# A change to a kernel

A Trainium2 kernel in raw Bass. Each change is traced through the code before it is run; then its result is given, and at the end why.

## The inputs

From the reference program:

~~~python
D_MODEL = 2048
BATCH = 1
SEQ = 256
DEPTH = 2
GRID_W = 64
CTX_LEN = 256
D_MIX = D_MODEL
D_CONV = D_MIX // 4
D_ATTN = D_MIX // 2
D_POOL = D_MIX // 4
N_HEADS = 8
V_DIM = D_ATTN // N_HEADS
QK_DIM = V_DIM // 2
ATTN_SCALE = QK_DIM ** -0.5
Q_BLOCK = 128
CONV_W = 3
POOL_WINDOWS = (2, 4, 8, 16)
N_POOL_GROUPS = 4
POOL_GROUP = D_POOL // N_POOL_GROUPS
ROPE_THETA = 10000.0
LN_EPS = 1e-5
RMS_EPS = 1e-5
DEEPNORM_ALPHA = (2 * DEPTH) ** 0.25
DEEPNORM_BETA = (8 * DEPTH) ** -0.25
SPLIT_SIZES = (D_CONV, D_CONV, D_CONV, D_CONV, D_ATTN, D_ATTN, D_ATTN, D_ATTN, D_POOL, D_POOL)
SPLIT_POINTS = tuple(int(s) for s in np.cumsum(SPLIT_SIZES)[:-1])
D_IN = sum(SPLIT_SIZES)
ATT_K_OFF = 4 * D_CONV + D_ATTN
ATT_V_END = 4 * D_CONV + 3 * D_ATTN
DEPTH_2 = 1
HEAD_DIM = 128
N_HEADS_MOBA = D_MODEL // (2 * HEAD_DIM)
N_HEADS_FOX = D_MODEL // (2 * HEAD_DIM)
MOBA_WIDTH = N_HEADS_MOBA * HEAD_DIM
FOX_WIDTH = N_HEADS_FOX * HEAD_DIM
MOBA_BLOCK = 256
MOBA_TOPK = 3
def setup_inputs(seed=0):
    out = dict(first_inputs(seed))
    for name, value in second_inputs(seed + 1).items():
        if name != "x":
            out[name + "_2"] = value
    return out
def setup_inputs(seed=0):
    import zlib
    import numpy as np
    out = dict(_drawn_inputs(seed))
    spreads = {}
    factors = {'ctx': 2.933,
     'b_mod': 5.718,
     'lam_q1': 8.0,
     'lam_k1': 8.0,
     'lam_q2': 8.0,
     'lam_k2': 8.0,
     'subln_g': 8.0,
     'pool_scale': 8.0,
     'norm_mix_g_2': 5.645,
     'norm_mlp_g_2': 3.241,
     'norm_final_g_2': 2.764}
    for name, (base, spread) in spreads.items():
        noise = np.random.default_rng([zlib.crc32(name.encode()), seed]).standard_normal(out[name].shape)
        drawn = base * np.exp(spread * noise) if base else spread * noise
        out[name] = __import__('jax').numpy.asarray(drawn.astype(out[name].dtype))
    for name, factor in factors.items():
        out[name] = (out[name] * factor).astype(out[name].dtype)
    return out
~~~

## The kernel

This version passes the check below. Parts that the changes do not touch are left out, as marked.

~~~python
import math
from contextlib import ExitStack
import numpy as np
import concourse.bass as bass
from concourse import mybir
F32 = mybir.dt.float32
F32R = mybir.dt.float32r
ALU = mybir.AluOpType
ACT = mybir.ActivationFunctionType
AX = mybir.AxisListType.X
P = 128
D = 2048
TOK = 256
WIDE = 2 * TOK
KT = D // P
LAYERS = 2
HEADS = 8
QK = 64
ALPHA = (2 * LAYERS) ** 0.25
# ... lines 20 to 30 left out
RAW_SLOTS = 4
SPLIT_SLOTS = 4
NMOD = 3 * D // P
# ... lines 34 to 41 left out
W_OUT0 = W_IN0 + 60
W_IN1 = W_OUT0 + 16
W_OUT1 = W_IN1 + 56
# ... lines 45 to 73 left out
    first, last = mods_before(turn), mods_before(turn + 1) - 1
# ... lines 75 to 81 left out
VEC_COLS = {}
# ... lines 83 to 91 left out
        self.engine, self.own, self.base, self.count, self.last = engine, own, 0, 0, None
    def inc_own(self, instruction):
        instruction.then_inc(self.own, 1)
        self.count += 1
        self.last = (self.own, self.base + self.count)
    def inc(self, instruction, semaphore, value):
        instruction.then_inc(semaphore, 1)
        self.last = (semaphore, value)
# ... lines 100 to 104 left out
        self.last = (self.own, self.base)
# ... lines 106 to 109 left out
        self.last = (self.own, self.base + self.count)
class Unit:
    def __init__(self, first, i=0, per=0, j=0):
        self.exact = (first, i, per, j)
        start = first + j
        assert per % RAW_SLOTS == 0 and (per == 0 or start >= AHEAD)
        self.fixed = start if per == 0 else None
        self.number = start + per * i
        place = weight_place(start)
        self.slot = place % RAW_SLOTS
        self.wave = place // RAW_SLOTS + per // RAW_SLOTS * i
        self.parity = start % 2
        self.bank = 0 if start < PAIRS else start % 2
        self.back = 1 if start <= PAIRS else 2
        self.taken = taken_before(start) + per * i
    def ahead(self, n):
        first, i, per, j = self.exact
        return Unit(first, i, per, j + n)
    def taken_as(self, number):
        self.taken = number
        return self
    def early(self, n):
        return self.fixed is not None and self.fixed < n
def two_blocks(nc, stream, tokens, cond, vectors, lam_in, pool_w, w_forget, rope, squares, tables, final_gain, out):
    ctx = ExitStack()
    with ctx:
# ... lines 136 to 154 left out
        res = place("res", [KT, WIDE])
# ... lines 156 to 181 left out
        mod = place("mod", [LAYERS * NMOD, 2])
# ... lines 183 to 187 left out
        tiny = place("tiny", [64])
# ... lines 189 to 199 left out
        eps_ln, eps_rms, one = (tiny[:, 8 + n:9 + n] for n in range(3))
# ... lines 201 to 221 left out
        x_res = [work[:, 2, :], work[:, 3, :]]
# ... lines 223 to 265 left out
        banks = [ctx.enter_context(nc.psum_tensor(f"bank{n}", [P, WIDE], F32)) for n in range(8)]
        gemm_bank, att = banks[0:2], banks[2:8]
# ... lines 268 to 287 left out
        half_used = sem("half_used")
        z_full = sem("z_full")
        z_used = sem("z_used")
# ... lines 291 to 315 left out
        xres_in = [sem(f"xres_in{n}") for n in range(2)]
# ... lines 317 to 365 left out
        act_own, dve_own, pool_own = sem("act_own"), sem("dve_own"), sem("pool_own")
# ... lines 367 to 376 left out
        SLOTS = len(IN_SLOTS)
# ... lines 378 to 386 left out
        def _(sp):
            def load(place, slot):
                sp.dma_start(raw[:, slot, :], stream[place]).then_inc(raw_full[slot], 16)
# ... lines 390 to 394 left out
            for place in range(PLACES + RAW_SLOTS):
                before = place - RAW_SLOTS
                if before in mod_at and mod_at[before] >= GATED:
                    sp.wait_ge(gate_used, mod_at[before] - GATED + 1)
# ... lines 399 to 406 left out
                elif before in mod_at:
                    sp.wait_ge(mod_mm, mod_at[before] + 1)
                elif before in weight_at:
                    sp.wait_ge(lo_done, 2 * weight_at[before] + 2)
# ... lines 411 to 436 left out
        def _(pool):
            own = InOrder(pool, pool_own)
            own.inc_own(pool.memset(pad_a[:], 0.0))
            def windows(l, g):
# ... lines 441 to 445 left out
                pool.wait_ge(z_used, Unit(W_IN[l] + V_UNITS[l] + SLOTS * g + 3).taken + 1)
# ... lines 447 to 502 left out
            for b in range(2):
                if b == 0:
                    pool.wait_ge(z_used, taken_before(W_OUT0))
                    pool.wait_ge(o_full, HEADS)
                pool.dma_start(x_res[b], tokens[:, b, :]).then_inc(xres_in[b], 16)
            with pool.Fori(0, KT // 2 - 1) as i:
                for b in range(2):
                    pool.wait_ge(z_used, taken_before(W_OUT0) + 2 * i + b + 1)
                    pool.dma_start(x_res[b], tokens[:, 2 * i + b + 2, :]).then_inc(xres_in[b], 16)
# ... lines 512 to 519 left out
        def _(act):
# ... lines 521 to 524 left out
            def round_half(unit, g):
                if g == 0:
                    act.wait_ge(raw_full[unit.slot], 16 * (unit.wave + 1))
                if not unit.early(2):
                    act.wait_ge(half_used, 2 * unit.number + g + 1 - SPLIT_SLOTS)
# ... lines 530 to 532 left out
            def take(unit, gain=None):
                act.wait_ge(half_used, 2 * unit.number + 2)
                if unit.fixed == PAIRS + 1:
                    act.wait_ge(mod_done, TURNS)
                elif not unit.early(V_UNITS[0] + 1):
                    act.wait_ge(z_used, unit.taken + 1 - unit.back)
# ... lines 539 to 541 left out
                else:
                    for s in range(2):
                        cols = slice(TOK * s, TOK * (s + 1))
# ... lines 545 to 547 left out
            def split(unit):
                round_half(unit, 0)
                round_half(unit, 1)
            def take_v(l, group, rows, used):
                act.wait_ge(half_used, used)
                for t in rows:
# ... lines 554 to 556 left out
                    else:
                        for n in range(2):
                            last = act.activation(v_heads(l, 4 + 2 * n, 2, t),
                                                  bank[:, TOK * n:TOK * (n + 1)].rearrange("p (h d) -> p h d", h=2), ACT.Copy)
                    own.inc(last, v_out, 8 * l + 4 * group + t + 1)
            def values(l):
                first = W_IN[l]
                if l == 0:
                    split(Unit(8))
                    take_v(0, 0, range(4), 16)
                    split(Unit(9))
                    take_v(0, 1, range(3), 16)
                    for n in range(10, 14):
                        split(Unit(n))
                    take_v(0, 1, range(3, 4), 24)
                    return
                split(Unit(first + 4))
                take_v(1, 0, range(4), 2 * first + 8)
                for n in range(5, 9):
                    split(Unit(first + n))
                split(Unit(first + 9))
                take_v(1, 1, range(4), 2 * first + 16)
            def slot(unit, gate=None, wide=True, after=None, last=False, gain=None, between=None, late=False, chain=None,
                     target=None):
                if not (last or between and late):
                    round_half(unit.ahead(2), 0)
                take(unit, gain)
                if chain:
                    chain()
                if between:
                    between()
                if gate is not None:
                    if wide:
                        own.wait_own()
                    else:
                        act.wait_ge(z_sum, gate - 16 + 1)
                    t = WIDE if wide else TOK
                    own.inc(act.activation(se[:, 0:t] if target is None else target, z[:, unit.bank, 0:t], ACT.Tanh, scale=0.5),
                               se_full, gate + 1)
                if not (last or between):
                    round_half(unit.ahead(2), 1)
                if after:
                    after()
            def take_mod(turn, b, row):
                act.wait_ge(mod_mm, mods_before(turn + 1))
                t = 2 * P if turn < KT else WIDE
                own.inc(act.activation(z[:, row, 0:t], gemm_bank[b][:, 0:t], ACT.Copy), modz_full, turn + 1)
            def round_even(k):
# ... lines 605 to 607 left out
                for s in range(2):
                    cols = slice(TOK * s, TOK * (s + 1))
                    last = act.activation(h_tmp[0][:, cols], res[:, k, cols], ACT.Identity,
                                          scale=mod[:, KT + k, s:s + 1], bias=mod[:, k, s:s + 1])
                own.inc_own(last)
                own.wait_own()
                act.activation(x[:, k, 0, :], h_tmp[0], ACT.Copy).then_inc(xhi_done, 1)
            act.wait_ge(cond_in, 16)
            act.activation(cond_e[:], cond_sb[:], ACT.Exp, scale=-1.0).then_inc(cond_exp, 1)
            for k in range(KT):
                take_mod(k, 0, 0)
                if k % 2 == 0:
                    if k:
                        split(Unit(k // 2))
                    act.wait_ge(mod_done, k + 1)
                    round_even(k)
                    if k == 0:
                        split(Unit(0))
                else:
                    act.wait_ge(h_odd, k // 2 + 1)
                    act.activation(x[:, k, 0, :], h_tmp[1], ACT.Copy).then_inc(xhi_done, 1)
            values(0)
            act.wait_ge(lam_sum, 1)
            for l in range(LAYERS):
                last = act.activation(tiny[:, 4 * l:4 * l + 2], tiny[:, 4 * l:4 * l + 2], ACT.Exp)
# ... lines 633 to 642 left out
            def late_tile(k):
                act.activation(x_late[:, k, 0, :], res[:, LATE[k], TOK:WIDE], ACT.Copy).then_inc(xhi_done, 1)
            def last_tiles(unit):
                act.wait_ge(ot_used, 8 + 7)
                late_tile(12)
                act.wait_ge(z_used, unit.taken)
                late_tile(13)
                act.wait_ge(z_used, unit.taken + 1)
                late_tile(14)
                round_half(unit.ahead(2), 1)
                act.wait_ge(ot_used, 8 + 8)
                late_tile(15)
            def layer_in(l):
                n_tiles = 4 if l == 0 else 2
                for unit, s, kind, p, half, wide in in_slots(l):
# ... lines 658 to 662 left out
                    def chain():
                        if kind in ("cu", "cg"):
                            n = 3 if l == 0 else 2
                            head = 2 * p + int(kind == "cg")
                            for c in range(n):
                                act.wait_ge(t_done, t_banks(l, head) + c + 1)
                                own.inc(act.activation(a_t[:, c, :], att[c][:, :], ACT.Copy),
# ... lines 670 to 681 left out
                    def after():
                        if kind in ("q", "k"):
# ... lines 684 to 686 left out
                            if l == 0:
                                act.activation((context_q if kind == "q" else context_k)[:], z[:, unit.bank, TOK:WIDE], ACT.Copy)
                            own.inc(act.activation(rounded, z[:, unit.bank, 0:TOK if kind == "q" else WIDE], ACT.Copy),
# ... lines 690 to 694 left out
                        if l == 0 and p == 3 and s in (8, 10):
                            y_tile(wide_tile(int(s == 10)), int(s == 10), slice(0, WIDE))
                        if l == 1 and p == 3 and 7 <= s <= 10:
                            if s == 7:
                                act.wait_ge(ot_used, 8 + 6)
                                act.wait_ge(z_used, unit.taken - 7)
# ... lines 701 to 705 left out
                    def rest_of_operand():
                        if l == 1:
                            round_half(unit.ahead(2), 0)
                            last_tiles(unit)
                            return
                        act.wait_ge(lo_done, 2 * W_OUT0 + 1)
                        for k in range(WIDE_FIRST, KT):
                            if k == 13:
                                act.wait_ge(y_all, 1)
                            y_tile(wide_tile(k), k, slice(0, WIDE))
                        round_half(unit.ahead(2), 1)
                    slot(unit, gate=gate, wide=wide, after=after, chain=chain if early else None,
                         between=rest_of_operand if p == 3 and s == SLOTS - 1 else None, late=l == 1)
            def rough_rsqrt(t, eps, n, variance, ready, value):
                act.activation(tiny[:, 61:62], one, ACT.Ln)
# ... lines 721 to 724 left out
            def square(l, k, b, unit=None):
# ... lines 726 to 728 left out
                else:
                    act.wait_ge(z_used, unit.taken + 1)
                if not isinstance(k, int):
                    act.wait_ge(csq_used, 16 * l + k - (1 if l else 0))
                elif l or k >= 2:
                    act.wait_ge(csq_used, 16 * l + k - 1)
                act.activation(squared[b][:, 0:t], res[:, k, 0:t], ACT.Square).then_inc(csq_full, 1)
            def plain_out(begin, turns):
                with act.Fori(0, turns) as i:
                    own.enter_loop(i, 0)
                    for j in range(4):
                        slot(Unit(begin, i, 4, j))
                    own.leave_loop(turns)
            def layer_out(l):
# ... lines 743 to 749 stand in the diff
                square(l, KT - 1, 1)
                if l == 0:
                    act.wait_ge(gate_sum, 1)
                    act.wait_ge(z_used, taken_before(W_IN1))
                    own.inc(act.activation(z[:, 1, :], gemm_bank[0][:, :], ACT.Copy), modz_full, TURNS + 1)
                for k in range(KT):
                    act.wait_ge(scaled, 16 * l + k + 1)
                    if l == 0:
                        h = work[:, k % 4, :]
                        if k >= 4:
                            act.wait_ge(x_full, 32 + k - 3)
                        for s in range(2):
                            cols = slice(TOK * s, TOK * (s + 1))
                            last = act.activation(h[:, cols], res[:, k, cols], ACT.Identity,
                                                  scale=mod[:, NMOD + KT + k, s:s + 1], bias=mod[:, NMOD + k, s:s + 1])
                        own.inc_own(last)
                        own.wait_own()
                        act.activation(x[:, k, 0, :], h, ACT.Copy).then_inc(xhi_done, 1)
                        if k == 7:
                            split(Unit(W_IN1 + 2))
                        if k == 12:
                            split(Unit(W_IN1 + 3))
                    else:
# ... lines 773 to 775 left out
                        act.activation(xs[:, k, 0, :], r, ACT.Copy, scale=vcol("norm_mix_g", k)).then_inc(xhi_done, 1)
# ... lines 777 to 779 left out
                        if k % 2 and k >= 7:
                            split(Unit(W_IN2 + 2 + (k - 7) // 2))
                if l == 1:
                    split(Unit(W_IN2 + 7))
            def y_tile(target, k, cols):
                act.activation(target[:, 0, 0:cols.stop - cols.start], res[:, k, cols], ACT.Copy).then_inc(xhi_done, 1)
# ... lines 786 to 794 left out
            act.activation(wf_hi[:], wf_raw[:], ACT.Copy).then_inc(f_hi, 1)
            norm(1, TOK)
            rough_rsqrt(TOK, eps_rms, 2, att[1], sq_used, KT + 1)
            split(Unit(W_IN2 + 8))
# ... lines 799 to 801 left out
            own.inc(act.activation(gate_rows, gate_rows, ACT.Ln, bias=one[0:HEADS, :]), f_exp, 1)
            def take_v2(group):
                act.wait_ge(half_used, 2 * (W_IN2 + (7 if group < 2 else 4 * group + 3)) + 2)
                for t in range(2):
                    own.inc(act.activation(res[:, 4 * group:4 * group + 4, TOK + P * t:TOK + P * (t + 1)],
                                              v2_banks[group][t][:, :].rearrange("p (h d) -> p h d", h=4), ACT.Copy,
                                              scale=mix_rms[:, t:t + 1]), v_out, 16 + 2 * group + t + 1)
            split(Unit(W_IN2 + 9))
# ... lines 810 to 812 left out
            for n in range(10, 14):
                split(Unit(W_IN2 + n))
            take_v2(2)
            for n in range(14, 18):
                split(Unit(W_IN2 + n))
# ... lines 818 to 827 left out
            for p in range(HEADS):
                for s, kind in enumerate(IN2_SLOTS):
                    unit = Unit(W_IN2 + V_UNITS2 + SLOTS2 * p + s)
                    def after():
                        if kind in ("ga0", "gb0"):
                            c = int(kind == "gb0")
                            act.wait_ge(t_done, TBANKS1 + 2 * p + c + 1)
                            own.inc(act.activation(a_t[:, c, 0:3 * P], att[2][:, 0:3 * P], ACT.Copy),
# ... lines 836 to 839 left out
                        if p == HEADS - 1 and k is not None:
                            y_tile(proj_tile(k), k, slice(TOK, WIDE))
                    def rest_of_operand():
                        act.wait_ge(lo_done, 2 * W_PROJ)
                        for k in range(PROJ_FIRST, KT):
                            if k == KT - 1:
                                act.wait_ge(y_all, 2)
                            y_tile(proj_tile(k), k, slice(TOK, WIDE))
                        round_half(unit.ahead(2), 1)
                    gate = 32 + 4 * p + s - 4 if s >= 4 else None
                    target = gates[:, KT * int(kind[1] == "b") + 2 * p + s % 2, :] if s >= 4 else None
                    slot(unit, gate=gate, wide=False, after=after, target=target,
                         between=rest_of_operand if p == HEADS - 1 and kind == "gb1" else None)
            with act.Fori(0, 4) as i:
                own.enter_loop(i, 0)
                for j in range(4):
                    unit = Unit(W_PROJ, i, 4, j)
                    round_half(unit.ahead(2), 0)
                    act.wait_ge(half_used, 2 * unit.number + 2)
                    act.wait_ge(z_used, unit.taken - 1)
                    act.activation(z_b[:, j % 2, :], att[j % 2][:, :], ACT.Copy, scale=0.5)
                    own.inc(act.activation(z[:, j % 2, :], gemm_bank[j % 2][:, :], ACT.Copy, scale=0.5),
                               z_full, unit.taken + 1)
                    round_half(unit.ahead(2), 1)
                    act.wait_ge(z_used, unit.taken + 1)
                    act.activation(out2_x[:, 0, 4 * i + j, :], res[:, 4 * i + j, TOK:WIDE], ACT.Copy).then_inc(xhi_done, 1)
                own.leave_loop(4)
            with act.Fori(0, 4) as i:
                own.enter_loop(i, 0)
                for j in range(4):
                    unit = Unit(W_OUT2, i, 4, j)
                    k = 4 * i + j
                    def after():
                        act.wait_ge(h_full, k + 1)
                        act.activation(mlp_x[:, k, 0, :], h_tmp[j % 2][:, 0:TOK], ACT.Copy).then_inc(xhi_done, 1)
                        square(2, k, j % 2, unit)
                    slot(unit, after=after)
                own.leave_loop(4)
            rough_rsqrt(TOK, eps_rms, 3, att[1], ms_done, 1)
            def up(first, c):
                with act.Fori(0, 4) as i:
                    own.enter_loop(i, 0)
                    for j in range(4):
                        unit = Unit(first, i, 4, j).taken_as(taken_before(W_MLP) + 16 * c + 4 * i + j)
                        k = 4 * i + j
                        def after():
                            act.wait_ge(h_full, 16 + 16 * c + k + 1)
                            act.activation(hidden[:, k, 0, :], h_tmp[0][:, 0:TOK], ACT.Copy).then_inc(xhi_done, 1)
                            if c == 0 and j % 2:
                                m = 2 * i + j // 2
                                act.wait_ge(turned, m + 1)
                                act.activation(res[:, bass.ds(m, 2, step=8), TOK:WIDE], halves(att[4 + j // 2][:, :]), ACT.Copy)\
                                   .then_inc(turned_in, 1)
                        slot(unit, after=after)
                    own.leave_loop(4)
            def split_ahead(unit):
                round_half(unit.ahead(2), 0)
                round_half(unit.ahead(2), 1)
# ... lines 898 to 904 left out
            def scale_out(t, pieces, full):
                act.wait_ge(token_done, t + 1)
                for n in pieces:
                    act.activation(by_token(t, n), by_token(t, n), ACT.Copy, scale=token_rstd[:, t:t + 1])\
# ... lines 909 to 933 left out
        def _(dve):
# ... lines 935 to 937 left out
            def ts(o, a, s1, op0, s2=None, op1=None):
                if op1 is None:
                    own.inc_own(dve.tensor_scalar(o, a, s1, None, op0))
                else:
                    own.inc_own(dve.tensor_scalar(o, a, s1, s2, op0, op1))
            def stt(o, a, s, b, op0, op1):
                own.inc_own(dve.scalar_tensor_tensor(out=o, in0=a, scalar=s, in1=b, op0=op0, op1=op1))
            def fence():
                own.inc_own(dve.memset(tiny[:, 60:61], 0.0))
                own.wait_own()
            def announce(semaphore, value):
                fence()
                own.inc(dve.memset(tiny[:, 62:63], 0.0), semaphore, value)
                own.wait_own()
            def rest_half(unit, g):
                dve.wait_ge(hi_done, 2 * unit.number + g + 1)
                n = 2 * unit.parity + g
# ... lines 955 to 968 stand in the diff
                    after()
                if not (last or between or apart):
                    rest_half(unit.ahead(2), 1)
                if tail:
                    tail()
            def stt_i(o, a, s, b, op0, op1):
                return dve.scalar_tensor_tensor(out=o, in0=a, scalar=s, in1=b, op0=op0, op1=op1)
            dve.memset(conv_in[:], 0.0)
            dve.memset(eps_ln, LN_EPS)
            dve.memset(eps_rms, RMS_EPS)
            dve.memset(cond_x[:], 0.0)
            own.inc_own(dve.memset(gate_ones[:], 0.0))
            own.wait_own()
            own.inc_own(dve.memset(gate_ones[:, 2 * (SHARE - 1):2 * SHARE - 1], 1.0))
            own.inc_own(dve.memset(one, 1.0))
            dve.wait_ge(cond_exp, 1)
            ts(cond_e[:], cond_e[:], 1.0, ALU.add)
# ... lines 986 to 993 left out
            for l in range(LAYERS):
                scales = VEC_COLS["b_mod"] + NMOD * l + KT
                ts(vec[:, scales:scales + KT], vec[:, scales:scales + KT], 1.0, ALU.add)
            halved = vec[:, VEC_COLS["pool_scale"]:VEC_COLS["pool_scale"] + 4 * LAYERS]
            ts(halved, halved, 0.5, ALU.mult)
            own.wait_own()
            def gate_products(k):
                place, group, q = mod_place(GATED + k), k // 4, k % 4
                dve.wait_ge(raw_full[place % RAW_SLOTS], 16 * (place // RAW_SLOTS + 1))
                for j in range(4):
# ... lines 1004 to 1007 left out
                    else:
                        own.wait_own()
                        last = stt_i(gate_acc[group], w, c, gate_acc[group], ALU.mult, ALU.add)
# ... lines 1011 to 1015 left out
            def share_products(d):
# ... lines 1017 to 1021 left out
                for s in range(2):
                    for j in range(4):
                        if s or j:
                            own.wait_own()
                        last = dve.scalar_tensor_tensor(out=z[:, 1, :], in0=raw[:, place % RAW_SLOTS, WIDE * j:WIDE * (j + 1)],
# ... lines 1027 to 1034 left out
                for s in range(2):
                    target = mod[:, m:m + 4, s]
                    start = vec[:, VEC_COLS["b_mod"] + m:VEC_COLS["b_mod"] + m + 4] if q == 0 else target
                    tt(target, part[:, :, s], start, ALU.add)
            def modulation(turn, b, places):
                dve.wait_ge(mod_sum, turn + 1)
                sums_at = gemm_bank[b][:, 0:8 * SHARE].rearrange("p (c g s) -> p g c s", c=4, s=2)
                for m, first, n, c, width in places:
                    for s in range(2):
                        target = mod[:, m:m + width * n, s].rearrange("p (g c) -> p g c", g=n)
                        bias = vec[:, VEC_COLS["b_mod"] + m:VEC_COLS["b_mod"] + m + width * n]
                        last = dve.tensor_tensor(target, sums_at[:, first:first + n, c:c + width, s],
# ... lines 1047 to 1058 left out
            def split(unit):
                rest_half(unit, 0)
                rest_half(unit, 1)
            def values(l):
                for n in range(W_IN[l] + 4 if l else 8, W_IN[l] + V_UNITS[l] + 2):
                    split(Unit(n))
            for k in range(KT):
                if k and k % 2 == 0:
                    split(Unit(k // 2))
                modulation(k, 0, [(k, 0, 1, 0, 1), (KT + k, 0, 1, 1, 1)])
                if k % 2:
# ... lines 1070 to 1073 left out
                    for s in range(2):
                        cols = slice(TOK * s, TOK * (s + 1))
                        last = dve.tensor_scalar(h_tmp[1][:, cols], res[:, k, cols], mod[:, KT + k, s:s + 1],
                                                 mod[:, k, s:s + 1], ALU.mult, ALU.add)
                    own.inc(last, h_odd, k // 2 + 1)
                rest_x(0, k, h_tmp[k % 2], x, WIDE)
                if k == 0:
                    split(Unit(0))
# ... lines 1082 to 1089 left out
            for l in range(LAYERS):
                last = dve.reduce_sum(tiny[:, 4 * l:4 * l + 2],
# ... lines 1092 to 1094 left out
            for l in range(LAYERS):
                tt(tiny[:, 4 * l + 2:4 * l + 3], tiny[:, 4 * l + 1:4 * l + 2], tiny[:, 4 * l:4 * l + 1], ALU.subtract)
                own.wait_own()
                ts(tiny[:, 4 * l + 3:4 * l + 4], tiny[:, 4 * l + 2:4 * l + 3], -LAM_INIT[l], ALU.add)
                ts(vcol("subln_g", l), vcol("subln_g", l), 0.5 * (1.0 - LAM_INIT[l]), ALU.mult)
# ... lines 1100 to 1103 left out
            def layer_in(l):
                n_tiles = 4 if l == 0 else 2
                ycols = slice(0, WIDE) if l == 0 else slice(TOK, WIDE)
# ... lines 1107 to 1110 left out
                for unit, s, kind, p, half, wide in in_slots(l):
# ... lines 1112 to 1125 left out
                    def epilogue(zz):
# ... lines 1127 to 1134 left out
                        if kind in ("q", "k"):
                            count = qk_count(l, h, kind)
                            target, cols = (q_x, slice(0, TOK)) if kind == "q" else (k_x, slice(0, WIDE))
# ... lines 1138 to 1146 left out
                            return dve.tensor_tensor(target[:, 1, :], zz[:, cols], target[:, 0, :].bitcast(F32), ALU.subtract)
                        if kind == "ag":
                            dve.wait_ge(se_full, gate + 1)
                            return stt_i(res[:, 4 * p + half, ycols], se[:, 0:t_y], 1.0, zt, ALU.add, ALU.mult)
# ... lines 1151 to 1153 left out
                        if kind == "cc":
# ... lines 1155 to 1157 left out
                            ts(seq(y), conv_in[:, 0:nseq, 0:TOK], w[0], ALU.mult)
# ... lines 1159 to 1161 left out
                            return stt_i(seq(y), conv_in[:, 0:nseq, 2:TOK + 2], w[2], seq(y), ALU.mult, ALU.add)
                        if kind == "cb":
                            return dve.tensor_tensor(y, y, zt, ALU.mult)
                        if kind == "cg":
                            twice_silu(zt)
                            own.wait_own()
                            return stt_i(y, se[:, 0:t_y], 0.5, y, ALU.mult, ALU.mult)
# ... lines 1169 to 1176 left out
                        return stt_i(y, att[5][:, 0:t_y], vcol("pool_scale", 4 * l + p), se[:, 0:t_y],
                                     ALU.mult, ALU.mult)
                    def before():
                        if s in (3, 8):
                            h = 2 * p + int(s == 8)
                            for t in range(n_tiles):
# ... lines 1183 to 1186 left out
                                ts(probs(t, 0), probs(t, 0), inv[:, 2 * t:2 * t + 1], ALU.mult)
                                own.wait_own()
                                own.inc(stt_i(probs(t, 0), probs(t, 1), inv[:, 2 * t + 1:2 * t + 2], probs(t, 0),
                                                 ALU.mult, ALU.add), a_full, tiles(l, h) + t + 1)
                    def after():
# ... lines 1192 to 1204 left out
                        elif s in (6, 11):
# ... lines 1206 to 1209 left out
                            own.inc(stt_i(y, att[4][:, 0:t_y], vcol("subln_g", l), y, ALU.mult, ALU.mult), ot_used, hh + 1)
# ... lines 1211 to 1215 left out
                    def tail():
# ... lines 1217 to 1219 left out
                    if l == 0 and unit.fixed in TURN_ENDS:
                        inner = before
                        def before():
                            later_modulation(KT + TURN_ENDS.index(unit.fixed))
                            inner()
                    first_tiles = None
                    if l == 0 and p == 3 and s == SLOTS - 1:
                        def first_tiles():
                            for k in range(WIDE_FIRST, 8):
                                wide_rest(k)
                    elif l == 1 and p == 3 and s == SLOTS - 1:
                        def first_tiles():
                            pass
                    slot(unit, epilogue, before, after, between=first_tiles, late=l == 1, tail=tail)
                    if l == 0 and unit.fixed + 2 in BESIDE_DVE:
                        share_products(BESIDE_DVE.index(unit.fixed + 2))
                if l == 0:
# ... lines 1237 to 1242 stand in the diff
                    tt(zz[:, 0:TOK], zz[:, 0:TOK], zz[:, TOK:WIDE], ALU.add)
                    own.wait_own()
                    r = res[:, k, 0:TOK]
                    return stt_i(r, zz[:, 0:TOK], mod[:, NMOD + 2 * KT + k, 0:1], r, ALU.mult, ALU.add)
                return epilogue
            def centre(l, k):
                t = WIDE if l == 0 else TOK
                own.wait_own()
                own.inc(stt_i(res[:, k, 0:t], att[0][:, 0:t], -float(KT), res[:, k, 0:t], ALU.mult, ALU.add),
                        cen_done, 16 * l + k + 1)
                if k == KT - 1:
                    return
# ... lines 1255 to 1263 left out
                for a in (total, total_sq):
                    own.inc_own(dve.memset(a, 0.0))
            def layer_out(l):
                own.wait_own()
                clear_sums()
                for k in range(KT):
                    def before():
                        if l == 1:
                            r = res[:, k, 0:TOK]
                            ts(r, r, vcol("ln_g", k), ALU.mult, vcol("ln_b", k), ALU.add)
                        if k >= 2:
                            add_square(l, k - 2, k % 2)
# ... lines 1276 to 1281 stand in the diff
                            centre(l, 0)
                        if k:
                            centre(l, k)
                        if l == 0 and k == 7:
                            fold_affine()
# ... lines 1287 to 1293 stand in the diff
                    own.wait_own()
                    r = res[:, k, 0:TOK]
                    return dve.tensor_tensor(r, r, zz[:, 0:TOK], ALU.add)
                return epilogue
            def finish_rsqrt(t, eps, n, variance=att[1], target=rstd):
                dve.wait_ge(lnx_done, n - 1)
                tt(newton[:, 0:t], rstd[:, 0:t], rstd[:, 0:t], ALU.mult)
                own.wait_own()
                stt(newton[:, 0:t], variance[:, 0:t], eps, newton[:, 0:t], ALU.add, ALU.mult)
                own.wait_own()
                ts(newton[:, 0:t], newton[:, 0:t], -0.5, ALU.mult, 1.5, ALU.add)
                own.wait_own()
                tt(target[:, 0:t], rstd[:, 0:t], newton[:, 0:t], ALU.mult)
                own.wait_own()
            def norm(l, t):
# ... lines 1309 to 1319 left out
                own.inc(stt_i(norm_var[:, 0:n], square_cols, LN_EPS, norm_var[:, 0:n], ALU.add, ALU.subtract), var_full, l + 1)
                own.inc(dve.memset(tiny[:, 62:63], 0.0), csq_used, 16 * l + KT)
                def minus(k):
                    tt(res[:, k, 0:t], res[:, k, 0:t], mean, ALU.subtract)
                def rest(k):
# ... lines 1325 to 1328 left out
                    own.inc(stt_i(xs[:, k, 1, :], res[:, k, 0:TOK], vcol("norm_mix_g", k),
# ... lines 1330 to 1338 left out
                for k in range(KT):
# ... lines 1340 to 1349 left out
                    if l == 0 and k == 7:
                        split(Unit(W_IN1 + 2))
                    if l == 0 and k == 12:
                        split(Unit(W_IN1 + 3))
# ... lines 1354 to 1356 left out
                    if l == 1 and k % 2 and k >= 7:
                        split(Unit(W_IN2 + 2 + (k - 7) // 2))
                for k in range(KT - 2, KT):
                    rest(k)
                if l == 1:
                    split(Unit(W_IN2 + 7))
            def fold_affine():
                gain, bias = (vec[:, VEC_COLS[v]:VEC_COLS[v] + KT] for v in ("ln_g", "ln_b"))
                own.wait_own()
                for s in range(2):
                    shift, scale = (mod[:, NMOD + c * KT:NMOD + (c + 1) * KT, s] for c in range(2))
# ... lines 1368 to 1370 left out
                    tt(scale, scale, gain, ALU.mult)
                own.wait_own()
                ts(gain, gain, ALPHA, ALU.mult)
                ts(bias, bias, ALPHA, ALU.mult)
# ... lines 1375 to 1377 left out
            rest_half(Unit(W_OUT0 + 1), 1)
# ... lines 1379 to 1384 left out
            for g in range(2):
                rest_half(Unit(W_OUT1 + 1), g)
# ... lines 1387 to 1391 left out
            own.inc(dve.memset(tiny[:, 62:63], 0.0), mix_ready, 1)
            split(Unit(W_IN2 + 8))
# ... lines 1394 to 1400 left out
            ts(log_rows, log_rows, vcol("b_forget", 0)[0:HEADS, :], ALU.add)
            own.wait_own()
            ts(gate_rows, log_rows, -1.0, ALU.mult)
# ... lines 1404 to 1406 left out
            ts(log_rows, log_rows, 0.0, ALU.min)
# ... lines 1408 to 1410 left out
            split(Unit(W_IN2 + 9))
            dve.wait_ge(mix_mm, 1)
            own.inc(dve.tensor_copy(mix_rms, att[1][:, TOK:TOK + 2]), mix_in, 1)
            ts(vec[:, VEC_COLS["slope"]:VEC_COLS["slope"] + HEADS], vec[:, VEC_COLS["slope"]:VEC_COLS["slope"] + HEADS],
               1.0 / HEAD_SCALE, ALU.mult)
            for n in range(10, 18):
                split(Unit(W_IN2 + n))
# ... lines 1418 to 1420 left out
            for p in range(HEADS):
                for s, kind in enumerate(IN2_SLOTS):
# ... lines 1423 to 1425 left out
                    def epilogue(zz):
                        zt = zz[:, 0:TOK]
                        cols = slice(TOK * c, TOK * (c + 1))
                        tt(zt, zt, zz[:, TOK:WIDE], ALU.add)
                        own.wait_own()
                        if kind[0] in "qk":
                            target = q_t if kind[0] == "q" else k_t
                            return dve.tensor_tensor(target[:, cols], zt, rms_mix, ALU.mult)
                        own.inc(dve.tensor_tensor(zt, zt, rms_mix, ALU.mult), z_sum, gate - 16 + 1)
                        dve.wait_ge(se_full, gate + 1)
                        return dve.memset(tiny[:, 61:62], 0.0)
                    def before():
# ... lines 1438 to 1454 left out
                        elif kind == "ga0":
                            dve.wait_ge(f_cum, p + 1)
                            ts(cum_f[:], att[4][:, TOK + 2:TOK + 4], 1.0 / HEAD_SCALE, ALU.mult)
                        elif kind == "gb0":
                            take_output(p, 0)
                    def after():
# ... lines 1461 to 1493 left out
                    slot(unit, epilogue, before, after,
                         between=rest_of_operand if p == HEADS - 1 and kind == "gb1" else None)
            with dve.Fori(0, 4) as i:
                own.enter_loop(i, STEPS["proj"])
                for j in range(4):
                    unit = Unit(W_PROJ, i, 4, j)
                    k = 4 * i + j
                    def epilogue(zz):
# ... lines 1502 to 1513 left out
            with dve.Fori(0, 4) as i:
                own.enter_loop(i, STEPS["out2"])
                for j in range(4):
                    k = 4 * i + j
                    def after():
# ... lines 1519 to 1529 left out
            def take_last(t, unit):
                dve.wait_ge(half_used, 2 * unit.number + 2)
# ... lines 1532 to 1538 left out
            def take_down(c, n, b, unit):
                dve.wait_ge(half_used, 2 * unit.number + 2)
# ... lines 1541 to 1549 left out
            for c in range(4):
                def up(unit, k):
                    def epilogue(zz):
# ... lines 1553 to 1558 left out
                    def after():
# ... lines 1560 to 1627 left out
        def _(pe):
            def product(unit, mode, phase, operand, halfway=None):
                bank = gemm_bank[unit.bank]
                tile = operand if callable(operand) else lambda k: operand[:, k]
                for g in range(2):
                    pe.wait_ge(lo_done, 2 * unit.number + g + 1)
                    if g == 0:
                        if unit.fixed == PAIRS + 1:
                            pe.wait_ge(mod_done, TURNS)
                        elif not unit.early(V_UNITS[0] + 1):
                            pe.wait_ge(z_full, unit.taken + 1 - unit.back)
# ... lines 1639 to 1657 left out
                    else:
                        apart = mode == "pair"
# ... lines 1660 to 1669 left out
                    ins.then_inc(half_used, 1)
            def value_half(unit, g, begin, to, phase, operand, ready=None, also=None, rows_of=None):
                pe.wait_ge(lo_done, 2 * unit.number + g + 1)
# ... lines 1673 to 1701 left out
                ins.then_inc(half_used, 1)
# ... lines 1703 to 1744 left out
            def value_tile(k, group, rows_of):
                unit, g = Unit(k // 2), k % 2
                pe.wait_ge(lo_done, 2 * unit.number + g + 1)
# ... lines 1748 to 1755 left out
                if group == 1:
                    ins.then_inc(half_used, 1)
# ... lines 1758 to 1801 left out
            def layer_in(l):
# ... lines 1803 to 1805 left out
                for unit, s, kind, p, half, wide in in_slots(l):
                    halfway = mod_beside(unit.fixed) if l == 0 else None
                    product(unit, "wide" if wide else "narrow", 2 * l, x, halfway)
                    if kind == "ag":
                        h = 2 * p + half
                        pe.wait_ge(z_used, unit.taken)
# ... lines 1812 to 1869 left out
            def pivot(l, t):
                pe.wait_ge(z_used, taken_before([W_OUT0, W_OUT1][l]) + 1)
                pe.matmul(att[0][:, 0:t], mean_w[:], res[:, 0, 0:t], start=True, stop=True).then_inc(pivot_done, 1)
            def means(l, t):
# ... lines 1874 to 1890 left out
                if l == 0:
                    pe.wait_ge(gate_used, KT)
                    pe.wait_ge(z_full, Unit(W_OUT0 + 14).taken + 1)
# ... lines 1894 to 1945 left out
            for p in range(HEADS):
                for s, kind in enumerate(IN2_SLOTS):
                    unit = Unit(W_IN2 + V_UNITS2 + SLOTS2 * p + s)
                    product(unit, "narrow", 4, xs)
                    if kind == "ka":
                        pe.wait_ge(f_full, 1)
                        pe.wait_ge(v_out, 16 + 8)
                        pe.wait_ge(z_used, unit.taken)
# ... lines 1954 to 1971 left out
                    if kind in ("qb", "ga0"):
                        c = int(kind == "ga0")
                        pe.wait_ge(z_used, unit.taken)
# ... lines 1975 to 1987 left out
                    elif kind in ("ga1", "gb1"):
                        c = int(kind == "gb1")
                        pe.wait_ge(at_full, TBANKS1 + 2 * p + c + 1)
                        pe.wait_ge(z_used, unit.taken)
# ... lines 1992 to 1998 left out
            def turn(m, b):
                pe.wait_ge(z_used, taken_before(W_OUT2) + 16)
# ... lines 2001 to 2010 left out
            def by_tokens(c, unit, q, b, tokens=range(2)):
                for g in range(2):
                    pe.wait_ge(lo_done, 2 * unit.number + g + 1)
# ... lines 2014 to 2025 left out
                    ins.then_inc(half_used, 1)
# ... lines 2027 to 2150 left out
    both = np.concatenate([a["x"][0], a["ctx"][0]], 0)
# ... lines 2152 to 2170 left out
~~~

## The check

Each version is built for the chip and then run in the instruction-level simulator with its race detector on. The run must end, and the outputs must be finite and agree with the reference within bounds. A version can fail by a data race, a semaphore race, a deadlock, NaN or inf, wrong values, a read of memory that it has not written, or a refusal by the build. The simulator fills memory that was never written with NaN and refuses most reads of bytes that still belong to an earlier tile. The race detector takes semaphore waits and drains, with what follows from them, as order. Queue order serves between TensorE's matmuls and transposes, except in the row-tile case below; on another engine it does not order a compute instruction's write after an earlier compute instruction's read, whatever the distance. It also counts as data races, when nothing orders them, two engines on one PSUM bank and 32-partition quadrant, reads included; two matmuls from different row tiles of one tiling mode into one bank and quadrant; and two Pool instructions in which different Q7 cores both read or both write the same 16 partitions, the cores being counted from each operand's start partition. A wait on an engine's compute instruction covers its earlier compute instructions. Most reads of SBUF or PSUM bytes last written under another tensor's name are refused, padding included.

## Change 1, to the kernel above

~~~diff
--- before.py
+++ after.py
@@ -743,7 +743,13 @@
                 for k in range(KT):
                     if k == KT - 1:
                         square(l, k - 1, 0)
-                    slot(Unit([W_OUT0, W_OUT1][l] + k), gain=k if l == 0 else None)
+                    unit = Unit([W_OUT0, W_OUT1][l] + k)
+                    if l == 0 and k == KT - 1:
+                        split(unit.ahead(2))
+                        act.wait_ge(z_used, unit.taken + 1)
+                        own.inc(act.activation(tiny[:, 58:59], one, ACT.Copy), z_full, unit.taken + 1)
+                    else:
+                        slot(unit, gain=k if l == 0 else None)
                     if 0 < k < KT - 1:
                         square(l, k - 1, (k + 1) % 2)
             def norm(l, t):
@@ -955,14 +961,17 @@
                 own.inc(dve.tensor_tensor(w_lo[:, n, :], raw[:, unit.slot, g * HALF:(g + 1) * HALF],
                                              w_hi[:, n, :].bitcast(F32), ALU.subtract),
                            lo_done, 2 * unit.number + g + 1)
-            def slot(unit, epilogue, before=None, after=None, last=False, between=None, late=False, tail=None, apart=False):
+            def slot(unit, epilogue, before=None, after=None, last=False, between=None, late=False, tail=None, apart=False, direct=False):
                 if not (last or between and late or apart):
                     rest_half(unit.ahead(2), 0)
                 if before:
                     before()
                 if between:
                     between()
-                dve.wait_ge(z_full, unit.taken + 1)
+                if direct:
+                    dve.wait_ge(half_used, 2 * unit.number + 2)
+                else:
+                    dve.wait_ge(z_full, unit.taken + 1)
                 own.wait_own()
                 own.inc(epilogue(z[:, unit.bank, :]), z_used, unit.taken + 1)
                 if after:
@@ -1237,6 +1246,14 @@
                     announce(y_all, 1)
             def residual(l, k, b, loaded):
                 def epilogue(zz):
+                    if l == 0 and k == KT - 1:
+                        for s in range(2):
+                            cols = slice(TOK * s, TOK * (s + 1))
+                            last = stt_i(res[:, k, cols], gemm_bank[1][:, cols], mod[:, 2 * KT + k, s:s + 1], x_res[b][:, cols],
+                                         ALU.mult, ALU.add)
+                            if s == 0:
+                                own.inc_own(last)
+                        return last
                     if l == 0:
                         dve.wait_ge(xres_in[b], 16 * loaded)
                         return stt_i(res[:, k, :], x_res[b], ALPHA, zz, ALU.mult, ALU.add)
@@ -1276,6 +1293,9 @@
                         if k == KT - 1:
                             add_square(l, k - 1, 0)
                             announce(sum_full, l + 1)
+                            if l == 0:
+                                dve.wait_ge(xres_in[k % 2], 16 * (k // 2 + 1))
+                                ts(x_res[k % 2], x_res[k % 2], ALPHA, ALU.mult)
                     def after():
                         if k == 1:
                             dve.wait_ge(pivot_done, l + 1)
@@ -1287,7 +1307,7 @@
                     if l == 0:
                         gate_products(k)
                     slot(Unit([W_OUT0, W_OUT1][l] + k), residual(l, k, k % 2, k // 2 + 1), before, after,
-                         apart=l == 1 and k == KT - 1)
+                         apart=l == 1 and k == KT - 1, direct=l == 0 and k == KT - 1)
             def add(k):
                 def epilogue(zz):
                     tt(zz[:, 0:TOK], zz[:, 0:TOK], zz[:, TOK:WIDE], ALU.add)
~~~

### Trace

Step 1. The hunks.
- ACT `layer_out`: for l=0, k=15, `slot(unit, gain=15)` becomes `split(unit.ahead(2))`, a wait on `z_used`, and a one-column Copy into `tiny[:, 58:59]` that increments `z_full`.
- DVE `slot`: new `direct` flag, which swaps the `z_full` wait for a `half_used` wait.
- `residual`: for l=0, k=15, two `stt_i` read `gemm_bank[1]`, `mod` and `x_res[b]`, and write `res[:, 15, cols]`.
- DVE `before`: for l=0, k=15, waits `xres_in[1]` and scales `x_res[1]` by ALPHA in place.
- DVE call: `direct` is true only at l=0, k=15.

Step 2. Numbers. The value units 0 to 11 come first, and four groups of twelve slots follow, which agrees with `W_OUT0 = W_IN0 + 60` for W_IN0 = 0. Thus W_OUT0 = 60, the special unit is 75, W_IN1 = 76. `self.bank = 0 if start < PAIRS else start % 2` gives bank 1 for 75, so the literal `gemm_bank[1]` is the bank that `product` writes through `gemm_bank[unit.bank]`. Call its taken count a. Unit 74 has a-1, and the first non-value unit of layer 1 (76+8=84) has a+1.

Step 3. Does DVE read `gemm_bank[1]` only after PE has finished? `dve.wait_ge(half_used, 2 * unit.number + 2)` is 152. Every `half_used` increment printed is attached to a PE matmul (`ins.then_inc(half_used, 1)`), two per unit, and PE matmuls complete in program order, so 152 means both halves of unit 75. Those increments come from one engine in order, so no mixed set of increments can meet the wait.

Step 4. Who writes `gemm_bank[1]` next? Unit 85 is the next odd `product`, with taken a+2; it waits `z_full >= a+2+1-2 = a+1`. That count now comes from the ACT Copy after `act.wait_ge(z_used, unit.taken + 1)`, and `z_used` a+1 is on the second DVE read. The chain DVE read, `z_used`, ACT, `z_full`, PE is closed. The layer-1 value units between need x, which `norm(0)` makes from `res` including tile 15, so they too follow. The gate matmul in PE is gated by `z_full` of W_OUT0+14, and its result is read by `act.activation(z[:, 1, :], gemm_bank[0][:, :], ...)`: bank 0, another bank than DVE's. No two engines meet on bank 1.

Step 5. Deadlock? ACT at k=15: `square(0, 14, 0)` needs `csq_used >= 13`, which DVE gives from earlier squares. Then `split(Unit(77))`: half 0 needs `half_used >= 2*77+0+1-4 = 151`, half 1 needs 152. Both come from PE unit 75, whose `lo_done` values 151 and 152 were made by DVE in slot 73, and whose `z_full` wait is a+1-2 = a-1, given by unit 73. Then ACT waits `z_used` a+1.
DVE at k=15: `rest_half(77, 0)` waits `hi_done` 155, given by the split's first half before ACT waits on `z_used`. `before` needs square 14, issued by ACT earlier still. The `half_used` wait needs only PE. The epilogue then raises `z_used`, and `rest_half(77, 1)` needs `hi_done` 156, already issued. No edge leads from DVE back to `z_full` a+1, so there is no cycle.

Step 6. Weight buffers: half 1 of unit 77 is now rounded before the tile is consumed instead of after. It overwrites the `w_hi` place of unit 75, and the 152 wait in `round_half` proves PE is done with it; DVE's own read of that place preceded `lo_done` 152, which PE waited for. Raw data is held by `raw_full` as before. The order is kept.

Step 7. `x_res[1]`: DVE waits `xres_in[1] >= 16*(15//2+1) = 128`. Pool loads b=1 once before the loop and seven times inside, so 8 × 16 = 128 exactly. The last load is token tile 2·6+1+2 = 15, released by `z_used` of the fourteenth tile, which is k=13, the preceding reader of that buffer. So tile 15 is what gets scaled, and no later load in that loop replaces it. `ts` is `inc_own`, and `own.wait_own()` in `slot` comes before the epilogue, so the same-engine read after write is waited for; the Trainium skill's Vector page says the pipeline drain alone would not make it safe.

Step 8. Arithmetic. Before: `x_res * ALPHA + zz`. After: `gemm * mod + (x_res * ALPHA)`. Is the gate row right? The gain branch of `take` is partly left out, but the layer-1 residual uses `NMOD + 2 * KT + k`, so layer 0's row is `2 * KT + k`, as written. The columns split by TOK match the visible `for s in range(2)` of `take`. Scaling happens once and only at k=15, so ALPHA is not applied twice.

Step 9. Operands. `scalar_tensor_tensor` takes one tensor from PSUM (`gemm_bank[1]`), a `[P,1]` fp32 scalar in SBUF, and one SBUF tensor. The PSUM page allows one PSUM tensor input per VectorE instruction. All start at partition 0, so no quadrant mismatch arises. `mod` was written by DVE in the modulation turns long before.

Step 10. Writes to `res[:, 15]`. Earlier readers are the operand copies; ACT's copy raises `xhi_done`, which PE must have before unit 75's matmuls, so the 152 wait covers them. `centre(0, 15)` starts with `own.wait_own()`, whose last is `z_used` a+1, covering both halves of the write. ACT's `square(0, 15, 1)` comes after the `z_used` wait on ACT's own queue and has the waits it had before.

Step 11. The dummy `tiny[:, 58:59]`. Printed users of `tiny` are columns 0 to 10 and 60 to 62; other assignments are left out, so a clash with 58 is not shown. Its source `one` is a DVE memset from the start, ordered by many waits. `z_full` stays incremented by ACT only, in order.

Step 12. `z[:, 1, :]` is no longer written for unit 75. `norm(0)` writes it later on ACT's own queue, after the branch's wait for `z_used` a+1, and nothing reads the missing tile: the epilogue ignores `zz`. The new DVE `inc_own` calls lie outside the Fori loops, so they add to the straight-line count rather than to the `STEPS` of a loop.

Step 13. Weighing. No fault is found. The riskiest new access is DVE's direct read of `gemm_bank[1]`; it is closed in front by `dve.wait_ge(half_used, 2 * unit.number + 2)` and behind by ACT's `act.wait_ge(z_used, unit.taken + 1)` ahead of the `z_full` increment. What remains is the unseen use of `tiny` column 58 and the hidden gain line. The forecast is that the version passes.

Verdict before the run: it passes the check (chance of passing: 88 in 100).

### Result

The version passed the check.

## Why change 1 passed

A near version failed with a data race:

~~~text
PsumBankConflict: PSUM bank conflict (core 0): DVE READ(bank1) and the earlier Activation READ(bank1) both use PSUM bank 1, partitions 0-31, and nothing orders them: the earlier instruction is Activation instruction #502 and engine DVE is only synchronized with Activation instructions through #500.
Prior Instruction I-1908 : ACT Activation out=[dt.float32@z_59_set+768:[[1024, 128], [1, 256]]] in=[dt.float32@bank1_set+256:[[512, 128], [1, 256]], 0, dt.float32@mod_83_set+95:[[192, 128], [1, 1]], 0] func=ActivationFunctionType.Copy  update:S[z_full]++1
[cut]
~~~

From that version to this one:

~~~diff
--- before.py
+++ after.py
@@ -744,5 +744,11 @@
                     if k == KT - 1:
                         square(l, k - 1, 0)
-                    slot(Unit([W_OUT0, W_OUT1][l] + k), gain=k if l == 0 else None)
+                    unit = Unit([W_OUT0, W_OUT1][l] + k)
+                    if l == 0 and k == KT - 1:
+                        split(unit.ahead(2))
+                        act.wait_ge(z_used, unit.taken + 1)
+                        own.inc(act.activation(tiny[:, 58:59], one, ACT.Copy), z_full, unit.taken + 1)
+                    else:
+                        slot(unit, gain=k if l == 0 else None)
                     if 0 < k < KT - 1:
                         square(l, k - 1, (k + 1) % 2)
~~~

At unit 75 DVE now reads `gemm_bank[1]` straight after `dve.wait_ge(half_used, 2 * unit.number + 2)`, which is 152 and speaks for PE and what PE had waited for, not for ACT's copy of this unit. ACT's `take` opens on that same count. So the easiest break is ACT still copying the bank while DVE reads it.

The near version did that: its ACT line was still `slot(Unit([W_OUT0, W_OUT1][l] + k), gain=k if l == 0 else None)`. The message names the pair: DVE's read of bank 1 and an ACT Copy from `bank1` column 256 into `z` element 768, raising `z_full`. Its scale at `mod` element 95 is 2·47+1, row `2 * KT + 15`, second column: tile 15 exactly. DVE no longer waited for `z_full`, so nothing ordered it after #502.

In the passing version the `if l == 0 and k == KT - 1` branch replaces that copy, so ACT does not touch bank 1 there. `act.wait_ge(z_used, unit.taken + 1)` before the dummy `z_full` increment also keeps PE's next odd `product` into the bank, unit 85, behind DVE's second read. In the kernel before the change there was no such pair: DVE waited for `z_full` and read `z`, not bank 1.

The deciding rule, two engines reading one bank and quadrant, stands in the message; the PSUM page agrees and reports hardware errors for read against read.

The trace in hindsight. The forecast was right. Steps 3 to 5 decided it: 152 on `half_used`, a+1 on `z_full` for unit 85, and no cycle through 151, 152, 155 and 156. 

Step 4 says "No two engines meet on bank 1" but argues only from PE's later units (unit 85 and the layer-1 value units) and the gate matmul in bank 0. That ACT's own copy is gone appears only in passing, in steps 1 and 12, and is never given as the reason.

The pass settles for the simulator the doubts about `tiny` column 58 and the hidden gain line; the message's `mod` element 95 also confirms step 8's gate row. Step 2's W_IN0 = 0 and step 10's `xhi_done` wait rested on left-out lines.

To carry over. When a consumer is moved from a staged copy to reading the PSUM bank itself, check that the old copying engine no longer reads that bank, or is ordered with the new reader, because two reads conflict too. Check also that the count which frees the bank is raised only after the new read.
